# Transformer block: four gated mixing branches followed by a gated feed-forward layer

A Trainium2 kernel in raw Bass, and a series of changes to it. Each change is traced through the code, then its result is given.

The kernel takes a 1024 by 1024 activation through a modulated norm, one convolution and three attention branches, a gated output projection with residual, a second norm and a feed-forward layer. Five engine programs run side by side and are ordered only by counting semaphores. The sync engine streams weight tiles into two `raw` slots; the scalar engine writes a high half, the Pool subtracts it to get the low half, and the tensor engine forms each weight product from three matmuls (`product`). PSUM is addressed as eight banks of `ps`, reused by every phase, and buffers such as `sig`, `prj`, `h_tmp`, `z` and `x1` are passed from phase to phase behind counts such as `s_z`, `s_zf`, `s_h` and `s_w_lo`.

## The inputs

The reference program's inputs, by name, type and shape:

~~~text
x: float32 [1, 1024, 1024]
c: float32 [1, 1024]
w_ada: float32 [1, 1024, 6144]
b_ada: float32 [1, 6144]
norm_g: float32 [1, 4, 1024]
w_in: float32 [1, 1024, 6856]
conv_w: float32 [1, 3, 256]
fox_bias: float32 [1, 4]
swa_sinks: float32 [1, 4]
w_branch: float32 [1, 4, 256, 1024]
w_o: float32 [1, 1024, 1024]
w_gate: float32 [1, 1024, 2816]
w_up: float32 [1, 1024, 2816]
w_down: float32 [1, 2816, 1024]
~~~

## The kernel

This version passes the check below. Parts that the changes do not touch are left out, as marked.

~~~python
from contextlib import ExitStack, contextmanager
import concourse.bass as bass
from concourse import mybir
F32 = mybir.dt.float32
F32R = mybir.dt.float32r
BF16 = mybir.dt.bfloat16
ALU = mybir.AluOpType
ACT = mybir.ActivationFunctionType
P = 128
D = 1024
L = 1024
KT = D // P
TT = L // P
HALF = 512
HD = 64
HEADS = 4
BW = 256
BT = BW // P
FF = -(-8 * D // (3 * 256)) * 256
FT = FF // P
FG = FT // 2
TOPK = min(256, L // 4)
KB0 = TOPK // P
WINDOW = 128
EPS = 1e-6
SCORE_ROUNDS, SWA_ROUNDS = 3, (5, 7)
BIG = 1e30
TAKEN = -3e38
VD, VF, VS, VWI, VFF = 0, 64, 320, 448, 452
VN = 456
T_IDX, T_CONV, T_FOX, T_SWA, T_AFS = 0, 3, 9, 13, 16
T_DSA = T_AFS + 3 * KT
T_GD = T_DSA + 2
T_WO = T_GD + KT
T_FFN = T_WO + KT
GT = (KT + BT) * P
FFN_AT = (0, 1, 3, 5)
FFN_AHEAD = ((1,), (2, 3), (4, 5), (6,))
WO_BANK = (0, 2, 4, 6, 2, 0, 4, 6)
NORM_BANK = (0, 4, 6, 2, 0, 2, 4, 6)
WO_TOGETHER = 3
FFN_FIRST = (0, 1, 3, 5, 2, 4)
ADA_LATE = [(chunk, k) for k in range(KT) for chunk in (2, 3, 4)] + [(2, KT)] + [(5, k) for k in range(KT + 1)]
ADA_G1, ADA_ALL = 2 * KT + 3 * KT + 1, 2 * KT + 4 * KT + 2
ADA_CUT = (0, 4, 8, 12, 16, 20, 25, 29, 34)
U_FOX, U_SWA, U_DSA = 0, HEADS * TT, HEADS * TT + TT
O_FOX, O_SWA, O_DSA = 0, 2 * TT, 3 * TT
MIX0 = 1
class Order:
    def __init__(self, eng, sem):
        self.eng, self.sem, self.base, self.k = eng, sem, 0, 0
    def mark(self, ins):
        ins.then_inc(self.sem, 1)
        self.k += 1
    def wait(self):
        self.eng.wait_ge(self.sem, self.base + self.k)
    def then_wait(self, ins):
        self.mark(ins)
        self.wait()
    @contextmanager
    def loop(self, n, per):
        start = self.base + self.k
        with self.eng.Fori(0, n) as i:
            self.base, self.k = start + i * per, 0
            yield i
            assert self.k == per, (self.k, per)
        self.base, self.k = start + n * per, 0
def build(nc, x, w_z, w_v, w_gates, w_o, w_ffn, w_ada, cols, rows, per_head, consts, window_bias, distance, out):
    with ExitStack() as ctx:
        def sb(name, shape, dt=F32):
            return ctx.enter_context(nc.sbuf_tensor(name, shape, dt))
        def sem(name):
            return ctx.enter_context(nc.semaphore(name))
# ... lines 74 to 107 left out
        ps = ctx.enter_context(nc.psum_tensor("ps", [P, 8, HALF], F32))
        ya_dram = nc.dram_tensor("ya_dram", (P, BT, L), F32, kind="Internal").ap()
        key_dram = nc.dram_tensor("key_dram", (HD, 2, L), F32, kind="Internal").ap()
        mix_dram = nc.dram_tensor("mix_dram", (P, KT, L), F32, kind="Internal").ap()
# ... lines 112 to 140 left out
        act2 = [sig, prj]
        def y_hi(buf):
            return y_t[:, buf, 0]
        def y_lo(buf):
            return y_t[:, buf, 1]
        vw = y_t[:, :, :, :, :].rearrange("p a b c n -> p (a b c n)")
# ... lines 147 to 167 left out
        def lo_halves(T):
            return 2 * sum(t < T for t in stack_order)
# ... lines 170 to 262 left out
        def group_bank(u):
            return ps[:, 2 + group_of(u)[0] % 2, :]
# ... lines 265 to 271 left out
        def window_cols(ap, b):
            v = ap.rearrange("p (h n) -> p h n", h=HEADS)
            return v[:, :, P:2 * P] if b == 0 else v
        def logits_ps(u):
            return ps[:, 4 + 2 * (u % 2):6 + 2 * (u % 2), :].rearrange("p a n -> p (a n)")
# ... lines 277 to 283 left out
        def o_banks(t):
            return ps[:, WO_BANK[t]:WO_BANK[t] + 2, :]
        def stack_scale(T):
            return HD ** -0.5 if stacks[T][0] == "q" and T >= T_FOX else 1.0
        def stack_parts(T):
            _, hi, lo = stacks[T]
            return list(zip(rows_of, hi, lo))
        def score_units(n):
            every = [(b, h) for b in range(KB0, TT) for h in range(HEADS)]
            last = 2 * (T_FOX - T_CONV) - 5
            upto = [len(every) * max(m, 0) // last for m in range(last + 1)] + [len(every)] * 5
            return [(i, *every[i]) for i in range(upto[n - 1] if n else 0, upto[n])]
        def gate_tiles(T):
            return T_AFS <= T < T_DSA or T_GD <= T < T_WO
        def width(T):
            return GT if gate_tiles(T) else D
# ... lines 300 to 303 left out
        def _(sp):
# ... lines 305 to 307 left out
            def ada_load(n, chunk, k):
                if n >= 3:
                    sp.wait_ge(s_ada_used, n - 2)
                src = w_ada[chunk, k] if k < KT else rows[chunk // 3:chunk // 3 + 1, :].partition_broadcast(P)
                sp.dma_start(ada_raw[n % 3], src).then_inc(s_ada[n % 3], 16)
            def tile_load(T, src, i=0, step=0):
                if T >= 2:
                    sp.wait_ge(s_w_lo, T - 1 + i * step)
                sp.dma_start(raw[:, T % 2, 0:src.shape[-1]], src).then_inc(s_raw[T % 2], 16)
            def x_load(t):
                sp.dma_start(xs[:, t], x[t * P:(t + 1) * P, :]).then_inc(s_xt[t], 16)
            for chunk in range(2):
                for k in range(KT):
# ... lines 321 to 343 left out
            for ch in range(BT):
                sp.dma_start(ya_back[:, ch], ya_dram[:, ch, :]).then_inc(s_ya_in, 16)
            with sp.Fori(0, 3 * KT // 2 - 1) as i:
                for j in range(2):
                    tile_load(T_AFS + 2 + j, w_gates[i * 2 + (2 + j)], i, 2)
            tile_load(T_DSA, w_z[T_AFS])
            tile_load(T_DSA + 1, w_z[T_AFS + 1])
            for dt in range(KT):
                sp.wait_ge(s_mix, MIX0 + 2 * (2 * KT + dt + 1))
                sp.dma_start(mix_dram[:, dt, :], z[:, dt]).then_inc(s_spill, 16)
            sp.dma_start(region_d[:, :], distance).then_inc(s_table, 16)
            for j in range(2):
                tile_load(T_GD + j, w_gates[3 * KT + j])
            sp.wait_ge(s_of, O_DSA + TT)
            sp.wait_ge(s_spill, 16 * KT)
            for dt in range(KT):
                sp.dma_start(z[:, dt], mix_dram[:, dt, :]).then_inc(s_refill, 16)
            for row in range(2):
                sp.dma_start(g_row[row], rows[2 + row:3 + row, :].partition_broadcast(P)).then_inc(s_rows, 16)
            for k in range(KT):
                for late in range(ADA_CUT[k], ADA_CUT[k + 1]):
                    ada_load(2 * KT + late, *ADA_LATE[late])
                T = T_GD + 2 + k
                tile_load(T, w_gates[3 * KT + T - T_GD] if T < T_WO else w_o[T - T_WO])
            for T in range(T_WO + 2, T_FFN):
                tile_load(T, w_o[T - T_WO])
            sp.wait_ge(s_mod, 4)
            sp.wait_ge(s_g_row, 2)
            for t in range(TT):
                sp.dma_start(x1[:, t], x[t * P:(t + 1) * P, :]).then_inc(s_xt[t], 16)
            for j, m in enumerate(FFN_FIRST):
                tile_load(T_FFN + j, w_ffn[m])
            with sp.Fori(1, FG) as i:
                for j in range(6):
                    tile_load(T_FFN + j, w_ffn[i * 6 + j], i, 6)
            for t in range(TT):
                sp.wait_ge(s_final, t + 1)
                sp.dma_start(out[t * P:(t + 1) * P, :], x1[:, t]).then_inc(s_out, 16)
            sp.wait_ge(s_out, 16 * TT)
        @block.tensor
        def _(pe):
            def product(o, a_hi, a_lo, m_hi, m_lo, first, last):
                pe.matmul(o, a_hi, m_hi, start=first, stop=False)
                pe.matmul(o, a_hi, m_lo, start=False, stop=False)
                return pe.matmul(o, a_lo, m_hi, start=False, stop=last)
            def tile_half(o, slot, half, k0=0, n=KT, m_hi=h_hi, m_lo=h_lo, read=None, between=None):
                for k in range(n):
                    w = slice((k0 + k) * P, (k0 + k + 1) * P)
                    c = slice(half * HALF, (half + 1) * HALF)
                    mm = product(o, w_t[:, slot, 0, w], w_t[:, slot, 1, w], m_hi[:, k, c], m_lo[:, k, c],
                                 k == 0, k == n - 1)
                    if read is not None:
                        mm.then_inc(read, 1)
                    if between is not None:
                        between(k)
                return mm
            def turn_x(t):
                pe.wait_ge(s_norm, t + 1)
                if t >= 2:
                    pe.wait_ge(s_hval, 2 * (t - 1))
                for k in range(KT):
                    mm = pe.transpose(ps[:, 2 * (t % 2) + k // 4, (k % 4) * P:(k % 4 + 1) * P],
                                      xs[:, t, k * P:(k + 1) * P], ident)
                mm.then_inc(s_ht, 1)
            def norm_x1(t):
                pe.wait_ge(s_norm, TT + t + 1)
                for k in range(KT):
                    mm = pe.matmul(ps[:, NORM_BANK[t] + k // 4, (k % 4) * P:(k % 4 + 1) * P],
                                   x1[:, t, k * P:(k + 1) * P], diag[:, t % 2, :], start=True, stop=True)
                mm.then_inc(s_ht, 1)
            pe.wait_ge(s_pack, 48)
            for c in range(2):
                pe.wait_ge(s_ada_used, (c + 1) * KT)
                for k in range(KT):
                    mm = pe.matmul(ps[:, 5, c * KT + k:c * KT + k + 1], ada_sum1[:, c, k * P:(k + 1) * P],
                                   ones[:, 0:1], start=True, stop=True)
            mm.then_inc(s_mod, 1)
            def token_major(t):
                pe.wait_ge(s_h, 2 * (t + 1))
                if t >= 2:
                    pe.wait_ge(s_vn, t - 1)
                c = slice(t * P, (t + 1) * P)
                for k in range(KT):
                    if t == 0 and k == KT // 2:
                        pe.wait_ge(s_vw_lo[1], 1)
                    mm = product(ps[:, 4 + t % 2, 0:VN], h_hi[:, k, c], h_lo[:, k, c], vw_hi[:, k, :],
                                 vw_lo[:, k, :], k == 0, k == KT - 1)
                mm.then_inc(s_v, 1)
            for t in range(2):
                turn_x(t)
            pe.wait_ge(s_vw_lo[0], 1)
            pe.wait_ge(s_mod, 2)
            for t in range(2, TT):
                turn_x(t)
# ... lines 438 to 440 left out
            def z_half(T, half):
# ... lines 442 to 444 left out
                if e >= 2:
                    pe.wait_ge(s_zf, e - 1)
                if T - 1 in stacks:
                    pe.wait_ge(s_z_lo, lo_halves(T - 1) + half + 1)
                tile_half(ps[:, half, :], T % 2, half).then_inc(s_z, 1)
            def z_group(T0, n):
                for T in range(T0, T0 + n):
                    z_half(T, 0)
                    z_half(T, 1)
            def wo_part(t, half, k):
                hi, lo = wo_at[k]
                tok, c = slice(t * P, (t + 1) * P), slice(half * HALF, (half + 1) * HALF)
                mm = product(ps[:, WO_BANK[t] + half, :], h_hi[:, k, tok], h_lo[:, k, tok], hi[:, c], lo[:, c],
                             k == 0, k == KT - 1)
                if k == KT - 1:
                    mm.then_inc(s_z, 1)
            def wo_tokens(t):
                for half in range(2):
                    for k in range(KT):
                        wo_part(t, half, k)
            def second_values_read(t):
                pe.wait_ge(s_hval, 2 * TT + t + 1)
                pe.wait_ge(s_hval_act, t + 1)
            def stack_product(o, Tq, keys_of, head, q, k):
                i = head % 2
                keys, keys_lo = keys_of
                queries = stacks[Tq][1][i]
                pe.matmul(o, queries[:, q], keys[i][:, k], start=True, stop=False)
                return pe.matmul(o, queries[:, q], keys_lo[i][:, k], start=False, stop=True)
# ... lines 474 to 560 left out
            def turn_out(u):
                g, _, last = group_of(u)
                if not last:
                    return
                pe.wait_ge(s_y_tok, g + 1)
# ... lines 566 to 569 left out
            def attention(u0, n):
                end = u0 + n
                logits(u0)
                logits(u0 + 1)
                for u in range(u0, end):
                    if u + 2 < end:
                        logits(u + 2)
                    turn(u)
                    if u - 2 >= u0:
                        turn_out(u - 2)
                    if u > u0:
                        values(u - 1)
                turn_out(end - 2)
                values(end - 1)
                turn_out(end - 1)
            z_group(T_FOX, 2)
            forget_sums(0)
            z_group(T_FOX + 2, 2)
            pe.wait_ge(s_forget, 2)
            pe.wait_ge(s_moved[T_FOX], 32)
            pe.wait_ge(s_moved[T_FOX + 2], 32)
            pe.wait_ge(s_lo_odd, 32)
            pe.wait_ge(s_lo_even, 16)
            attention(U_FOX, 2 * TT)
            pe.wait_ge(s_pt, 2 * TT)
            z_group(T_SWA, 1)
            forget_sums(2)
            z_group(T_SWA + 1, 2)
            pe.wait_ge(s_forget, 4)
            pe.wait_ge(s_zf, 2 * T_AFS)
            pe.wait_ge(s_moved[T_FOX + 1], 32)
            pe.wait_ge(s_moved[T_FOX + 3], 32)
            pe.wait_ge(s_lo_odd, 64)
            pe.wait_ge(s_lo_even, 32)
            attention(U_FOX + 2 * TT, 2 * TT + TT)
            pe.wait_ge(s_pt, U_DSA)
            pe.wait_ge(s_of, O_DSA)
            def gate_tile(T, buf, i=0, read=None, between=None):
                pe.wait_ge(s_w_lo, i * 2 + (T + 1))
                for half in range(2):
                    pe.wait_ge(s_zf, i * 4 + (2 * T + half - 1))
                    tile_half(ps[:, half, :], T % 2, half, read=read if half else None,
                              between=None if half else between)
                    tile_half(ps[:, 2 + half, :], T % 2, half, KT, BT, y_hi(buf), y_lo(buf)).then_inc(s_z, 1)
            def gate_pairs(T0, buf, n=KT // 2):
                with pe.Fori(0, n) as i:
                    for j in range(2):
                        gate_tile(T0 + j, buf, i)
            pe.wait_ge(s_ya, 1)
            gate_pairs(T_AFS, 0)
            gate_pairs(T_AFS + KT, 1)
            pe.wait_ge(s_ys, 1)
            gate_pairs(T_AFS + 2 * KT, 0)
            z_group(T_DSA, T_GD - T_DSA)
            pe.wait_ge(s_moved[T_DSA], 32)
            pe.wait_ge(s_key_in, 64)
            attention(U_DSA, HEADS * TT)
            pe.wait_ge(s_pt, U_DSA + HEADS * TT)
            pe.wait_ge(s_of, O_DSA + TT)
            gate_pairs(T_GD, 1, KT // 2 - 1)
            gate_tile(T_WO - 2, 1)
            def row_sums(j):
                for c in range(2):
                    mm = pe.matmul(ps[:, 4 + 2 * j + c, :], ones, ada_sum2[:, 3 * j, c * HALF:(c + 1) * HALF],
                                   start=True, stop=True)
                mm.then_inc(s_row_sums, 1)
            pe.wait_ge(s_ada_used, ADA_G1)
            row_sums(0)
            def column_sums(k):
                for c in range(2):
                    mm = pe.matmul(ps[:, 7, c * KT + k:c * KT + k + 1], ada_sum2[:, 1 + c, k * P:(k + 1) * P],
                                   ones[:, 0:1], start=True, stop=True)
                if k == KT - 1:
                    mm.then_inc(s_mod, 1)
            gate_tile(T_WO - 1, 1, read=s_h_read, between=column_sums)
            for k in range(KT):
                pe.wait_ge(s_w_lo, T_WO + k + 1)
                pe.wait_ge(s_mix_lo, k + 1)
                if k == 0:
                    pe.wait_ge(s_g_row, 1)
                    for half in range(2):
                        wo_part(2, half, k)
                    for half in range(2):
                        pe.wait_ge(s_zf, 2 * T_WO - 1 + half)
                        for t in range(2):
                            wo_part(t, half, k)
                else:
                    for t in range(WO_TOGETHER):
                        for half in range(2):
                            wo_part(t, half, k)
                if k == KT // 2:
                    pe.wait_ge(s_ada_used, ADA_ALL)
                    pe.wait_ge(s_mod, 4)
                    row_sums(1)
            pe.wait_ge(s_g_row, 2)
            pe.wait_ge(s_mod, 4)
            wo_tokens(3)
            norm_x1(0)
            pe.wait_ge(s_x1, 2)
            wo_tokens(4)
            pe.wait_ge(s_x1, 3)
            norm_x1(1)
            pe.wait_ge(s_x1, 4)
            norm_x1(2)
            second_values_read(0)
            wo_tokens(5)
            pe.wait_ge(s_x1, 5)
            norm_x1(3)
            second_values_read(1)
            wo_tokens(6)
            pe.wait_ge(s_x1, 6)
            norm_x1(4)
            second_values_read(2)
            wo_tokens(7)
# ... lines 684 to 687 left out
            def ffn_half(i, j, half):
                f, up = j // 2, j % 2
                if f:
                    pe.wait_ge(s_a if up else s_silu2, i * 4 + (half + 1))
                tile_half(ps[:, 2 * up + half, :], (T_FFN + j) % 2, half).then_inc(s_z, 1)
            def first_half(j, half):
                up, n = j % 2, 2 * half + j // 2
# ... lines 695 to 701 left out
                for k in range(KT):
                    w = slice(k * P, (k + 1) * P)
                    mm = product(ps[:, 2 * up + n % 2, :], hi[:, w], lo[:, w], h_hi[:, k, c], h_lo[:, k, c],
                                 k == 0, k == KT - 1)
                mm.then_inc(s_z, 1)
            def ffn_weights(i, j):
                pe.wait_ge(s_w_lo, i * 6 + (T_FFN + FFN_AT[j] + 1))
            def ffn_down(i, first=False):
                for q in range(2 * TT):
# ... lines 711 to 713 left out
                    if q == TT:
                        pe.wait_ge(s_a_lo, 4 if first else i * 4 + 4)
                    if not first:
                        pe.wait_ge(s_yf, i * 16 + (q - 3))
                    elif q >= 4:
# ... lines 719 to 726 left out
            second_values_read(4)
            pe.wait_ge(s_h, 3 * TT)
            first_half(0, 0)
            pe.wait_ge(s_x1, 8)
# ... lines 731 to 734 left out
            for j in range(2, 4):
                pe.wait_ge(s_w_lo, T_FFN + j + 1)
                first_half(j, 0)
            pe.wait_ge(s_h, 4 * TT)
            for j in range(4):
                first_half(j, 1)
# ... lines 741 to 750 left out
        def _(act):
            order = Order(act, act_order)
            def split_hi(T, i=0, step=0, n=None):
                act.wait_ge(s_raw[T % 2], 16 * (T // 2 + 1) + i * (8 * step))
                if T >= 2:
                    act.wait_ge(s_z, 2 * (T - 1) + i * (2 * step))
                n = n or width(T)
                act.activation(w_t[:, T % 2, 0, 0:n], raw[:, T % 2, 0:n], ACT.Copy).then_inc(s_w_hi, 1)
            def z_half(T, half):
# ... lines 760 to 762 left out
                if T in stacks:
# ... lines 764 to 768 left out
                    for rows_, dst, _ in stack_parts(T):
                        ins = act.activation(dst[rows_, c], ps[rows_, half, :], ACT.Copy, scale=stack_scale(T))
                    ins.then_inc(s_zf, 1)
                    return
                if T == T_CONV + 4 and half == 0:
# ... lines 774 to 776 left out
                dst, scale = z_dest(T, half)
                act.activation(dst, ps[:, half, :], ACT.Copy, scale=scale).then_inc(s_zf, 1)
            def z_group(T0, n):
                for T in range(T0, T0 + n):
                    z_half(T, 0)
                    z_half(T, 1)
# ... lines 783 to 791 left out
            def square_sum(src, col, squares):
                order.then_wait(act.activation(squares, src, ACT.Square, accum_out=stat[:, col:col + 1]))
            def banks(b):
                return ps[:, b:b + 2, :].rearrange("p a n -> p (a n)")
            def roots(c0, c1, s):
                act.activation(root[:, c0:c1], stat[:, c0:c1], ACT.Sqrt, scale=1.0 / D,
                               bias=eps[:, 0:1]).then_inc(s, 1)
# ... lines 799 to 801 left out
            def vw_hi_half(i):
                act.wait_ge(s_rawv[i], 16)
                act.activation(vw_hi_flat[:, vw_half[i]], raw_v[:, vw_half[i]], ACT.Copy).then_inc(s_vw_hi, 1)
            def x_root(t):
                act.wait_ge(s_xt[t], 16)
                square_sum(xs[:, t], t, banks(6))
                roots(t, t + 1, s_root)
            def v_out(t):
                act.wait_ge(s_v, t + 1)
                act.activation(vn[:, t, :], ps[:, 4 + t % 2, 0:VN], ACT.Copy).then_inc(s_vn, 1)
# ... lines 812 to 865 left out
            def attention(u0, n):
                end = u0 + n
                exponentials(u0)
                for u in range(u0, end):
                    kind, b, h = units[u]
                    if u + 1 < end:
                        exponentials(u + 1)
                    act.wait_ge(s_t, u + 1)
                    if u >= u0 + 2:
                        act.wait_ge(s_pv, u - 1)
                    bank = ps[:, 0:2, :].rearrange("p a n -> p (a n)")
                    if kind == "swa":
                        dst, src = window_cols(pt[u % 2], b), window_cols(bank, b)
                    else:
                        dst, src = pt[u % 2][:, 0:(b + 1) * P], bank[:, 0:(b + 1) * P]
                    act.activation(dst, src, ACT.Copy).then_inc(s_pt, 1)
                    if u >= u0 + 2:
                        group_hi(u - 2)
                group_hi(end - 2)
                group_hi(end - 1)
# ... lines 886 to 890 left out
            act.activation(y_hi(0), ya_back[:, :, :], ACT.Copy).then_inc(s_ya_hi, 1)
            def gate_tile(T, m, i=0, halves=(0, 1)):
                for half in halves:
                    act.wait_ge(s_z, i * 4 + (2 * T + half + 1))
                    act.wait_ge(s_mix, i * 4 + (MIX0 + m + half))
                    act.activation(sig, ps[:, half, :], ACT.Sigmoid)
                    act.activation(prj, ps[:, 2 + half, :], ACT.Copy).then_inc(s_zf, 1)
            def gate_pairs(T0, m0, n=KT // 2):
                with act.Fori(0, n) as i:
                    for j in range(2):
                        split_hi(T0 + j + 1, i, 2, GT)
                        gate_tile(T0 + j, m0 + 2 * j, i)
            def wo_hi(k):
                T = T_WO + k
                act.wait_ge(s_raw[T % 2], 16 * (T // 2 + 1))
                if 2 <= k < 4:
                    act.wait_ge(s_z, 2 * T_WO)
                if k >= 4:
                    act.wait_ge(s_mix_lo, 2 * (k - 4) + 1)
                act.activation(wo_at[k][0], raw[:, T % 2, 0:D], ACT.Copy).then_inc(s_w_hi, 1)
            def mix_hi(dt):
                act.wait_ge(s_mix, MIX0 + 6 * KT + 2 * (dt + 1))
                act.wait_ge(s_h_read, dt + 1)
                act.activation(h_hi[:, dt], z[:, dt], ACT.Copy).then_inc(s_mix_hi, 1)
            gate_pairs(T_AFS, 0)
            act.activation(y_hi(0), y_s, ACT.Copy).then_inc(s_ys_hi, 1)
# ... lines 917 to 920 left out
            gate_pairs(T_GD, 6 * KT, KT // 2 - 1)
            split_hi(T_WO - 1, n=GT)
            gate_tile(T_WO - 2, 8 * KT - 4)
            wo_hi(0)
            wo_hi(1)
            gate_tile(T_WO - 1, 8 * KT - 2, halves=(0,))
            for k in range(4):
                mix_hi(k)
            gate_tile(T_WO - 1, 8 * KT - 2, halves=(1,))
            wo_hi(2)
            for k in range(4, KT - 1):
# ... lines 932 to 936 left out
            def first_split(j):
                T = T_FFN + j
                act.wait_ge(s_raw[T % 2], 16 * (T // 2 + 1))
                if j >= 2:
                    act.wait_ge(s_z, 2 * T_FFN)
                dst = w_t[:, T % 2, 0, 0:D] if j < 2 else wide_a[:, 2 * (j - 2)] if j < 4 else y_hi(1)[:, j - 4, :]
                act.activation(dst, raw[:, T % 2, 0:D], ACT.Copy).then_inc(s_w_hi, 1)
            first_split(0)
            first_split(1)
            def o_root(t):
                act.wait_ge(s_z, 2 * (T_WO + t + 1))
                square_sum(o_banks(t).rearrange("p a (b n) -> p a b n", b=2), TT + t, waste)
                roots(TT + t, TT + t + 1, s_oroot)
            def x1_root(t):
                act.wait_ge(s_x1, t + 1)
                square_sum(x1[:, t].rearrange("p (a b n) -> p a b n", a=2, b=2), 2 * TT + t, waste)
                roots(2 * TT + t, 2 * TT + t + 1, s_root)
            def h_values(t):
                act.wait_ge(s_ht, TT + t + 1)
                act.wait_ge(s_h, 2 * (TT + t))
                for kk in range(KT // 2, KT):
                    ins = act.activation(h_tmp[:, kk * P:(kk + 1) * P],
                                         ps[:, NORM_BANK[t] + 1, (kk - KT // 2) * P:(kk - KT // 2 + 1) * P],
                                         ACT.Identity, scale=mod_col[:, 3, kk:kk + 1], bias=mod_col[:, 2, kk:kk + 1])
                ins.then_inc(s_hval_act, 1)
            def second_h(t):
                h_values(t)
                h_hi_part(2 * (TT + t))
                h_hi_part(2 * (TT + t) + 1)
            o_root(0)
            for t in range(1, WO_TOGETHER):
                o_root(t)
                x1_root(t - 1)
            x1_root(WO_TOGETHER - 1)
            for t, turned in ((3, (0,)), (4, (1, 2)), (5, (3,)), (6, (4,))):
                o_root(t)
                for u in turned:
                    second_h(u)
                x1_root(t)
            o_root(7)
            second_h(5)
            x1_root(7)
            first_split(2)
            second_h(6)
            first_split(3)
            second_h(7)
            def ffn_group(i, last):
                def split(m):
                    T = T_FFN + m
                    act.wait_ge(s_raw[T % 2], 16 * (T // 2 + 1) + i * 48)
                    if m in (2, 4):
                        dst = y_hi(1)[:, m // 2 - 1, :]
                    else:
                        j = {0: 0, 1: 1, 3: 2, 5: 3, 6: 4}[m]
                        act.wait_ge(s_z, i * 8 + (2 * (T_FFN + j) - 2))
                        dst = w_t[:, (T_FFN + j) % 2, 0, 0:D]
                    act.activation(dst, raw[:, T % 2, 0:D], ACT.Copy).then_inc(s_w_hi, 1)
                for j in range(4):
                    for m in FFN_AHEAD[j]:
                        if m < 6 or not last:
                            split(m)
                    f, up = j // 2, j % 2
                    for half in range(2):
                        n = 2 * f + half
                        c = slice(half * HALF, (half + 1) * HALF)
                        if up:
                            act.wait_ge(s_a, i * 4 + (n + 1))
                            act.activation(y_hi(0)[:, f, c], act2[half], ACT.Copy).then_inc(s_a_hi, 1)
                        else:
                            act.wait_ge(s_z, i * 8 + (2 * (T_FFN + j) + half + 1))
                            if n == 0:
                                act.wait_ge(s_h, 4 * TT)
                            if f:
                                act.wait_ge(s_a_lo, i * 4 + (half + 1))
                            act.activation(act2[half], ps[:, half, :], ACT.Silu).then_inc(s_silu2, 1)
            for n in range(4):
                act.wait_ge(s_z, 2 * T_FFN + 2 * n + 1)
                if n == 0:
                    act.wait_ge(s_h, 4 * TT)
                if n >= 2:
                    act.wait_ge(s_a_lo, n - 1)
                act.activation(act2[n % 2], ps[:, n % 2, :], ACT.Silu).then_inc(s_silu2, 1)
                if n < 2:
                    first_split(4 + n)
                if n == 3:
                    T = T_FFN + 6
                    act.wait_ge(s_raw[T % 2], 16 * (T // 2 + 1))
                    act.activation(w_t[:, T % 2, 0, 0:D], raw[:, T % 2, 0:D], ACT.Copy).then_inc(s_w_hi, 1)
                act.wait_ge(s_a, n + 1)
                act.activation(y_hi(0)[:, n % 2, n // 2 * HALF:(n // 2 + 1) * HALF], act2[n % 2],
                               ACT.Copy).then_inc(s_a_hi, 1)
            with act.Fori(1, FG - 1) as i:
                ffn_group(i, False)
            ffn_group(FG - 1, True)
            for t in range(TT):
                act.wait_ge(s_yf, 16 * (FG - 1) + 2 * (t + 1))
                square_sum(z[:, t], t, banks(0))
                roots(t, t + 1, s_yroot)
        @block.gpsimd
        def _(pool):
            order = Order(pool, pool_order)
            pool.memset(eps[:, :], EPS).then_inc(s_mix, 1)
            def split_lo(T, i=0, step=0, n=None):
                n = n or width(T)
                pool.wait_ge(s_w_hi, T + 1 + i * step)
                pool.tensor_tensor(w_t[:, T % 2, 1, 0:n], raw[:, T % 2, 0:n],
                                   w_t[:, T % 2, 0, 0:n].bitcast(F32), ALU.subtract).then_inc(s_w_lo, 1)
            def h_lo_part(v):
                pool.wait_ge(s_h_hi, v + 1)
                t, kh = (v // 2) % TT, v % 2
                at = (slice(None), slice(4 * kh, 4 * kh + 4), slice(t * P, (t + 1) * P))
                pool.tensor_tensor(h_lo[at], h_tmp[:, kh * HALF:(kh + 1) * HALF].rearrange("p (k n) -> p k n", k=4),
                                   h_hi[at].bitcast(F32), ALU.subtract).then_inc(s_h, 1)
            part = vw_half[0]
            pool.wait_ge(s_vw_hi, 1)
# ... lines 1052 to 1058 left out
            def stack_moves(T):
                kind, hi, lo = stacks[T]
                if kind == "k":
                    pool.wait_ge(s_zf, 2 * T + 2)
                    moves = [(hi[i], hi[i], i) for i in range(2)]
                else:
# ... lines 1065 to 1068 left out
            def lo_moves(pair):
                T = T_FOX + 2 + pair
# ... lines 1071 to 1080 left out
            for T in range(1, T_AFS + 1):
# ... lines 1082 to 1084 left out
                if T - 1 in (T_FOX + 2, T_FOX + 3):
                    lo_moves(T - 1 - T_FOX - 2)
            def gate_tile(T, dt, first, i=0):
                for half in range(2):
                    c = slice(half * HALF, (half + 1) * HALF)
                    pool.wait_ge(s_zf, i * 4 + (2 * T + half + 1))
                    mix = z[:, i * 2 + dt, c]
                    if first:
                        pool.tensor_tensor(mix, sig, prj, ALU.mult).then_inc(s_mix, 1)
                    else:
                        order.then_wait(pool.tensor_tensor(sig, sig, prj, ALU.mult))
                        pool.tensor_tensor(mix, mix, sig, ALU.add).then_inc(s_mix, 1)
            def gate_pairs(T0, first, n=KT // 2):
                with order.loop(n, 0 if first else 4) as i:
                    for j in range(2):
                        split_lo(T0 + j + 1, i, 2, GT)
                        gate_tile(T0 + j, j, first, i)
            def wo_lo(k):
                T = T_WO + k
                hi, lo = wo_at[k]
                pool.wait_ge(s_w_hi, T + 1)
                if k >= 4:
                    pool.wait_ge(s_mix_lo, 2 * (k - 4) + 2)
                pool.tensor_tensor(lo, raw[:, T % 2, 0:D], hi.bitcast(F32), ALU.subtract).then_inc(s_w_lo, 1)
# ... lines 1109 to 1136 left out
            def first_split_lo(j):
                T = T_FFN + j
# ... lines 1139 to 1160 left out
            T = T_FFN + 6
# ... lines 1162 to 1164 left out
            def ffn_group(i, last):
                def split(m):
                    T = T_FFN + m
# ... lines 1168 to 1187 left out
            for t in range(TT - 1):
                pool.wait_ge(s_y_norm, t + 1)
                pool.tensor_tensor(x1[:, t], x1[:, t], z[:, t], ALU.add).then_inc(s_final, 1)
        @block.vector
        def _(dve):
# ... lines 1193 to 1205 left out
            def normed_x(t):
                dve.wait_ge(s_root, t + 1)
                order.then_wait(dve.reciprocal(rstd[:, t:t + 1], root[:, t:t + 1]))
                dve.tensor_scalar(xs[:, t], xs[:, t], rstd[:, t:t + 1], None, ALU.mult).then_inc(s_norm, 1)
            dve.wait_ge(s_silu, 1)
            for chunk in range(2):
# ... lines 1212 to 1214 left out
            def mod_columns(at, i, g):
                dve.tensor_tensor(mod_col[:, i, :], at[:, 0:KT], bias_col[i], ALU.add)
                order.then_wait(dve.tensor_tensor(mod_col[:, i + 1, :], at[:, KT:2 * KT], bias_col[i + 1], ALU.add))
                return dve.scalar_tensor_tensor(mod_col[:, i + 1, :], mod_col[:, i + 1, :], 1.0, g, ALU.add, ALU.mult)
            dve.wait_ge(s_mod, 1)
            mod_columns(ps[:, 5, :], 0, g0_col).then_inc(s_mod, 1)
            dve.wait_ge(s_mod, 2)
            def make_diag(t, col):
                if t >= 2:
                    dve.wait_ge(s_ht, TT + t - 1)
                dve.tensor_scalar(diag[:, t % 2, :], ident, rstd[:, col:col + 1], None, ALU.mult) \
                   .then_inc(s_norm, 1)
            def h_values(count, i):
                dve.wait_ge(s_ht, count + 1)
                for kh in range(2 if count < TT else 1):
                    v = 2 * count + kh
                    if v >= 2:
                        dve.wait_ge(s_h, v - 1)
                    bank = (2 * (count % 2) if count < TT else NORM_BANK[count - TT]) + kh
                    for k in range(4):
# ... lines 1235 to 1258 left out
            def stack_lo_half(T, half):
                c = slice(half * HALF, (half + 1) * HALF)
                dve.wait_ge(s_zf, 2 * T + half + 1)
                if T == T_FOX + 1 and half == 0:
                    dve.wait_ge(s_moved[T_FOX], 32)
# ... lines 1264 to 1267 left out
            def stack_lo(T):
                for half in range(2):
                    stack_lo_half(T, half)
# ... lines 1271 to 1303 left out
            for c in range(BT):
                dve.wait_ge(s_zf, 2 * (T_CONV + 2 * c + 2))
                dve.tensor_tensor(conv_z[:, 2:L + 2], z[:, 2 * c], z[:, 2 * c + 1], ALU.mult).then_inc(s_prod, 1)
                dve.wait_ge(s_prod, c + 1)
                order.wait()
                order.then_wait(dve.tensor_scalar(pt[c], conv_z[:, 0:L], conv_w[:, c, 0:1], None, ALU.mult))
                for k in (1, 2):
                    order.then_wait(dve.scalar_tensor_tensor(pt[c], conv_z[:, k:L + k], conv_w[:, c, k:k + 1],
                                                             pt[c], ALU.mult, ALU.add))
            for c in range(BT):
                dve.wait_ge(s_zf, 2 * (T_CONV + 5 + c))
                dve.tensor_tensor(pt[c], pt[c], z[:, 2 * c], ALU.mult).then_inc(s_conv, 1)
            def forget_spread(h0):
                for j in range(2):
                    spread = lg[j].rearrange("p (t n) -> p t n", t=TT)
                    dve.tensor_tensor(spread, upper.unsqueeze(1).broadcast_to((P, TT, P)),
                                      fe[:, :, h0 + j:h0 + j + 1].broadcast_to((P, TT, P)), ALU.mult) \
                       .then_inc(s_fu, 1)
# ... lines 1322 to 1374 left out
            def biased(u):
# ... lines 1376 to 1381 left out
                if kind == "swa":
# ... lines 1383 to 1391 left out
                    order.then_wait(dve.tensor_tensor(mx[:, s, :], mx[:, s, :], sinks, ALU.max))
                    order.then_wait(dve.tensor_scalar(neg[:, s, :], mx[:, s, :], -1.0, None, ALU.mult))
                    dve.tensor_tensor(sink_e[:, u % 4, :], sinks, neg[:, s, :], ALU.add).then_inc(s_neg, 1)
                    return
# ... lines 1396 to 1400 left out
                dve.wait_ge(s_lg, u + 1)
                dve.tensor_scalar(neg[:, s, 0:1], mx[:, s, 0:1], -1.0, None, ALU.mult).then_inc(s_neg, 1)
            def attention(u0, n):
                end = u0 + n
                dsa = units[u0][0] == "dsa"
                if dsa:
                    dsa_bias(u0)
                biased(u0)
                for u in range(u0, end):
                    if u + 1 < end:
                        if dsa:
                            dsa_bias(u + 1)
                        biased(u + 1)
                    if u >= u0 + 2:
                        group_norm(u - 2)
                    if u >= u0 + 3:
                        group_lo(u - 3)
                group_norm(end - 2)
                group_lo(end - 3)
                group_norm(end - 1)
                group_lo(end - 2)
                group_lo(end - 1)
# ... lines 1423 to 1448 left out
            def g_rows(j):
                dve.wait_ge(s_row_sums, j + 1)
                sums = ps[:, 4 + 2 * j:6 + 2 * j, :].rearrange("p a n -> p (a n)")
                dve.tensor_tensor(g_row[j], sums, g_row[j], ALU.mult).then_inc(s_g_row, 1)
            g_rows(0)
            dve.wait_ge(s_mod, 3)
            mod_columns(ps[:, 7, :], 2, g2_col).then_inc(s_mod, 1)
            for dt in range(KT):
                dve.wait_ge(s_mix_hi, dt + 1)
                dve.tensor_tensor(h_lo[:, dt], z[:, dt], h_hi[:, dt].bitcast(F32), ALU.subtract).then_inc(s_mix_lo, 1)
            g_rows(1)
            dve.wait_ge(s_g_row, 2)
            def residual(t):
                dve.wait_ge(s_oroot, t + 1)
                dve.wait_ge(s_xt[t], 32)
                c, o = TT + t, o_banks(t).rearrange("p a n -> p (a n)")
                order.then_wait(dve.reciprocal(rstd[:, c:c + 1], root[:, c:c + 1]))
                order.then_wait(dve.scalar_tensor_tensor(o, o, rstd[:, c:c + 1], g_row[0], ALU.mult, ALU.mult))
                dve.tensor_tensor(x1[:, t], o, x1[:, t], ALU.add).then_inc(s_x1, 1)
            def second_norm(t):
                dve.wait_ge(s_root, TT + t + 1)
                c = 2 * TT + t
                order.then_wait(dve.reciprocal(rstd[:, c:c + 1], root[:, c:c + 1]))
                make_diag(t, c)
# ... lines 1473 to 1491 left out
            def y_norm(t):
                dve.wait_ge(s_yroot, t + 1)
                order.then_wait(dve.reciprocal(rstd[:, t:t + 1], root[:, t:t + 1]))
                dve.scalar_tensor_tensor(z[:, t], z[:, t], rstd[:, t:t + 1], g_row[1], ALU.mult, ALU.mult) \
                   .then_inc(s_y_norm, 1)
# ... lines 1497 to 1515 left out
            dve.wait_ge(s_final, TT - 1)
            dve.tensor_tensor(x1[:, TT - 1], x1[:, TT - 1], z[:, TT - 1], ALU.add).then_inc(s_final, 1)
def _host():
    import numpy as np
# ... lines 1520 to 1529 left out
def kernel(x, c, w_ada, b_ada, norm_g, w_in, conv_w, fox_bias, swa_sinks, w_branch, w_o, w_gate, w_up, w_down):
# ... lines 1531 to 1541 left out
    def span(a, n=P):
        return list(range(a, a + n))
    def tile(w, columns):
        return w[:, columns].reshape(-1, P, len(columns)).transpose(1, 0, 2).reshape(P, -1)
# ... lines 1546 to 1568 left out
    def column(v):
        return v.reshape(KT, P).T
# ... lines 1571 to 1582 left out
    for name, a in feeds.items():
        a = np.ascontiguousarray(a)
        arrays[f"in_{name}"] = a
        args[name] = nc.dram_tensor(f"in_{name}", a.shape, mybir.dt.from_np(a.dtype), kind="ExternalInput").ap()
    args["out"] = nc.dram_tensor("out", (L, D), F32, kind="ExternalOutput").ap()
# ... lines 1588 to 1591 left out
~~~

## The check

Each version is built for the chip and then run in the instruction-level simulator with its race detector on. The run must end, and the outputs must be finite and agree with the reference within bounds. A version can fail by a data race (a PSUM bank conflict among them), a semaphore race, a deadlock, NaN or inf, wrong values, a read of memory that it has not written, or a refusal by the build. The simulator fills memory that was never written with NaN and refuses most reads of bytes that still belong to an earlier tile.

## Change 1, to the kernel above

This one passes the check and is taken as given; a later change starts from it.

~~~diff
--- before.py
+++ after.py
@@ -367,10 +367,12 @@
                 tile_load(T, w_gates[3 * KT + T - T_GD] if T < T_WO else w_o[T - T_WO])
             for T in range(T_WO + 2, T_FFN):
                 tile_load(T, w_o[T - T_WO])
-            sp.wait_ge(s_mod, 4)
-            sp.wait_ge(s_g_row, 2)
-            for t in range(TT):
-                sp.dma_start(x1[:, t], x[t * P:(t + 1) * P, :]).then_inc(s_xt[t], 16)
+                if T == T_WO + 5:
+                    sp.wait_ge(s_mod, 4)
+                    sp.wait_ge(s_g_row, 2)
+                if T >= T_WO + 5:
+                    for t in range(TT)[(T - T_WO - 5) * 3:(T - T_WO - 4) * 3]:
+                        sp.dma_start(x1[:, t], x[t * P:(t + 1) * P, :]).then_inc(s_xt[t], 16)
             for j, m in enumerate(FFN_FIRST):
                 tile_load(T_FFN + j, w_ffn[m])
             with sp.Fori(1, FG) as i:
~~~

## Change 2, on top of change 1

~~~diff
--- before.py
+++ after.py
@@ -375,7 +375,7 @@
                         sp.dma_start(x1[:, t], x[t * P:(t + 1) * P, :]).then_inc(s_xt[t], 16)
             for j, m in enumerate(FFN_FIRST):
                 tile_load(T_FFN + j, w_ffn[m])
-            with sp.Fori(1, FG) as i:
+            with sp.Fori(0, FG) as i:
                 for j in range(6):
                     tile_load(T_FFN + j, w_ffn[i * 6 + j], i, 6)
             for t in range(TT):
~~~

The change starts the sync engine's loop over later `w_ffn` groups at 0 instead of 1, after the `FFN_FIRST` loads. Two things are to be checked: whether the `s_w_lo` wait in `tile_load` holds each refill until the previous tile in that `raw` slot has been split, and whether the tile in `raw` at each `s_raw` count is the `w_ffn` tile its consumer expects.

`tile_load` waits for `s_w_lo` at `T - 1 + i * step` and then fills `raw[:, T % 2]`; `T - 1` is the count left by the split of tile `T - 2`, the slot's previous occupant. The `FFN_FIRST` loads are tiles 58 to 63 with waits 57 to 62. The loop then begins with `i = 0`, `j = 0`: T is 58 again, its wait is 57, and the count has already reached 62. The occupant of slot 0 is tile 62, whose split brings the count to 63.

The sync engine thus issues the reload straight after tile 63, with nothing showing that tile 62's load has landed. Two DMAs on one queue are not ordered in their writes (the Trainium skill, "DMA: Bandwidth & Descriptors"), so two writes of `raw` slot 0 race.

The contents are wrong as well. The reload brings `w_ffn[0]` as the 33rd load of slot 0, while the scalar engine's first feed-forward group, at `n == 3`, waits for 16 * (64 // 2 + 1), 33 loads, to split `w_ffn[6]`. That fault needs the reload to have landed, so the race is met first.

Verdict: it fails with a data race.

Result: the version failed with a data race.

~~~text
RaceCondition: Single-core race (core 0)
WRITE(raw) without proper synchronization with prior op WRITE(raw) that updates s_raw0 to 512, but this WRITE only waited on s_raw0 >= 496. Both are SDMA packets (numbered per (queue, engine) ring, over the whole run, in the order their producers registered them): prior is packets on HWDGE queue of SP (qSPDynamicHW) engines 0,1,2,3,4,5,6,7,8,9,10,11,12,13,14,15 (#159 on engine 0); current is packets on HWDGE queue of SP (qSPDynamicHW) engines 0,1,2,3,4,5,6,7,8,9,10,11,12,13,14,15 (#161 on engine 0): same ring (engine 0), but no packet from #159 up to (not including) #161 carries DMB or WB, and [cut]
[cut]
~~~

## Change 3, to the kernel above

This one passes the check and is taken as given; a later change starts from it.

~~~diff
--- before.py
+++ after.py
@@ -386,7 +386,7 @@
                 pe.matmul(o, a_hi, m_hi, start=first, stop=False)
                 pe.matmul(o, a_hi, m_lo, start=False, stop=False)
                 return pe.matmul(o, a_lo, m_hi, start=False, stop=last)
-            def tile_half(o, slot, half, k0=0, n=KT, m_hi=h_hi, m_lo=h_lo, read=None, between=None):
+            def tile_half(o, slot, half, k0=0, n=KT, m_hi=h_hi, m_lo=h_lo, read=None):
                 for k in range(n):
                     w = slice((k0 + k) * P, (k0 + k + 1) * P)
                     c = slice(half * HALF, (half + 1) * HALF)
@@ -394,8 +394,6 @@
                                  k == 0, k == n - 1)
                     if read is not None:
                         mm.then_inc(read, 1)
-                    if between is not None:
-                        between(k)
                 return mm
             def turn_x(t):
                 pe.wait_ge(s_norm, t + 1)
@@ -604,12 +602,11 @@
             attention(U_FOX + 2 * TT, 2 * TT + TT)
             pe.wait_ge(s_pt, U_DSA)
             pe.wait_ge(s_of, O_DSA)
-            def gate_tile(T, buf, i=0, read=None, between=None):
+            def gate_tile(T, buf, i=0, read=None):
                 pe.wait_ge(s_w_lo, i * 2 + (T + 1))
                 for half in range(2):
                     pe.wait_ge(s_zf, i * 4 + (2 * T + half - 1))
-                    tile_half(ps[:, half, :], T % 2, half, read=read if half else None,
-                              between=None if half else between)
+                    tile_half(ps[:, half, :], T % 2, half, read=read if half else None)
                     tile_half(ps[:, 2 + half, :], T % 2, half, KT, BT, y_hi(buf), y_lo(buf)).then_inc(s_z, 1)
             def gate_pairs(T0, buf, n=KT // 2):
                 with pe.Fori(0, n) as i:
@@ -635,28 +632,21 @@
                 mm.then_inc(s_row_sums, 1)
             pe.wait_ge(s_ada_used, ADA_G1)
             row_sums(0)
-            def column_sums(k):
-                for c in range(2):
+            for c in range(2):
+                for k in range(KT):
                     mm = pe.matmul(ps[:, 7, c * KT + k:c * KT + k + 1], ada_sum2[:, 1 + c, k * P:(k + 1) * P],
                                    ones[:, 0:1], start=True, stop=True)
-                if k == KT - 1:
-                    mm.then_inc(s_mod, 1)
-            gate_tile(T_WO - 1, 1, read=s_h_read, between=column_sums)
+            mm.then_inc(s_mod, 1)
+            gate_tile(T_WO - 1, 1, read=s_h_read)
             for k in range(KT):
                 pe.wait_ge(s_w_lo, T_WO + k + 1)
                 pe.wait_ge(s_mix_lo, k + 1)
                 if k == 0:
+                    pe.wait_ge(s_zf, 2 * T_WO)
                     pe.wait_ge(s_g_row, 1)
+                for t in range(WO_TOGETHER):
                     for half in range(2):
-                        wo_part(2, half, k)
-                    for half in range(2):
-                        pe.wait_ge(s_zf, 2 * T_WO - 1 + half)
-                        for t in range(2):
-                            wo_part(t, half, k)
-                else:
-                    for t in range(WO_TOGETHER):
-                        for half in range(2):
-                            wo_part(t, half, k)
+                        wo_part(t, half, k)
                 if k == KT // 2:
                     pe.wait_ge(s_ada_used, ADA_ALL)
                     pe.wait_ge(s_mod, 4)
@@ -975,8 +965,8 @@
                 x1_root(t)
             o_root(7)
             second_h(5)
+            first_split(2)
             x1_root(7)
-            first_split(2)
             second_h(6)
             first_split(3)
             second_h(7)
~~~

## Change 4, on top of change 3

This one passes the check and is taken as given; a later change starts from it.

~~~diff
--- before.py
+++ after.py
@@ -367,10 +367,12 @@
                 tile_load(T, w_gates[3 * KT + T - T_GD] if T < T_WO else w_o[T - T_WO])
             for T in range(T_WO + 2, T_FFN):
                 tile_load(T, w_o[T - T_WO])
-            sp.wait_ge(s_mod, 4)
-            sp.wait_ge(s_g_row, 2)
-            for t in range(TT):
-                sp.dma_start(x1[:, t], x[t * P:(t + 1) * P, :]).then_inc(s_xt[t], 16)
+                if T == T_WO + 5:
+                    sp.wait_ge(s_mod, 4)
+                    sp.wait_ge(s_g_row, 2)
+                if T >= T_WO + 5:
+                    for t in range(TT)[(T - T_WO - 5) * 3:(T - T_WO - 4) * 3]:
+                        sp.dma_start(x1[:, t], x[t * P:(t + 1) * P, :]).then_inc(s_xt[t], 16)
             for j, m in enumerate(FFN_FIRST):
                 tile_load(T_FFN + j, w_ffn[m])
             with sp.Fori(1, FG) as i:
@@ -386,7 +388,7 @@
                 pe.matmul(o, a_hi, m_hi, start=first, stop=False)
                 pe.matmul(o, a_hi, m_lo, start=False, stop=False)
                 return pe.matmul(o, a_lo, m_hi, start=False, stop=last)
-            def tile_half(o, slot, half, k0=0, n=KT, m_hi=h_hi, m_lo=h_lo, read=None):
+            def tile_half(o, slot, half, k0=0, n=KT, m_hi=h_hi, m_lo=h_lo, read=None, between=None):
                 for k in range(n):
                     w = slice((k0 + k) * P, (k0 + k + 1) * P)
                     c = slice(half * HALF, (half + 1) * HALF)
~~~

## Change 5, on top of change 4

~~~diff
--- before.py
+++ after.py
@@ -388,7 +388,7 @@
                 pe.matmul(o, a_hi, m_hi, start=first, stop=False)
                 pe.matmul(o, a_hi, m_lo, start=False, stop=False)
                 return pe.matmul(o, a_lo, m_hi, start=False, stop=last)
-            def tile_half(o, slot, half, k0=0, n=KT, m_hi=h_hi, m_lo=h_lo, read=None, between=None):
+            def tile_half(o, slot, half, k0=0, n=KT, m_hi=h_hi, m_lo=h_lo, read=None):
                 for k in range(n):
                     w = slice((k0 + k) * P, (k0 + k + 1) * P)
                     c = slice(half * HALF, (half + 1) * HALF)
@@ -644,11 +644,17 @@
                 pe.wait_ge(s_w_lo, T_WO + k + 1)
                 pe.wait_ge(s_mix_lo, k + 1)
                 if k == 0:
-                    pe.wait_ge(s_zf, 2 * T_WO)
                     pe.wait_ge(s_g_row, 1)
-                for t in range(WO_TOGETHER):
                     for half in range(2):
-                        wo_part(t, half, k)
+                        wo_part(2, half, k)
+                    for half in range(2):
+                        pe.wait_ge(s_zf, 2 * T_WO - 1 + half)
+                        for t in range(2):
+                            wo_part(t, half, k)
+                else:
+                    for t in range(WO_TOGETHER):
+                        for half in range(2):
+                            wo_part(t, half, k)
                 if k == KT // 2:
                     pe.wait_ge(s_ada_used, ADA_ALL)
                     pe.wait_ge(s_mod, 4)
~~~

The change removes `between` from `tile_half` and, at `k == 0`, issues `wo_part` for token tile 2 first, then tiles 0 and 1 behind a per-half `s_zf` wait. Two things are to be checked: whether each per-half `s_zf` count covers the last gate tile's reads of the `ps` banks then written, and whether `s_g_row` 1 covers all earlier reads of banks 4 and 5.

`wo_part(t, half, 0)` writes bank `WO_BANK[t] + half`, so half 0 of tiles 0 and 1 takes banks 0 and 2, and half 1 takes banks 1 and 3. For tile 49 the scalar engine's `gate_tile` reads `ps[:, half, :]`, then `ps[:, 2 + half, :]`, and the second read raises `s_zf` to 2 * 49 + half + 1: 99, then 100. Its queue is strict FIFO (the Trainium skill, "PSUM — Partial Sum Buffer"). The waits `2 * T_WO - 1 + half` are 99 and 100, so each pair of banks is read before it is written.

Tile 2 takes banks 4 and 5. `row_sums(0)` filled them; `g_rows(0)` reads both and raises `s_g_row` to 1. The last `gate_tile` already waited for `s_zf` 98, and the scalar engine's remaining gate reads use banks 0 to 3, so `s_g_row` 1 is enough. The operands stand behind `s_w_lo` 51 and `s_mix_lo` 1. `s_g_row` 1 and `s_zf` 100 rest on matmuls issued earlier, so no wait closes a circle.

Verdict: it passes the check.

Result: the version passed the check.

## Change 6, to the kernel above

~~~diff
--- before.py
+++ after.py
@@ -394,8 +394,6 @@
                                  k == 0, k == n - 1)
                     if read is not None:
                         mm.then_inc(read, 1)
-                    if between is not None:
-                        between(k)
                 return mm
             def turn_x(t):
                 pe.wait_ge(s_norm, t + 1)
@@ -635,13 +633,12 @@
                 mm.then_inc(s_row_sums, 1)
             pe.wait_ge(s_ada_used, ADA_G1)
             row_sums(0)
-            def column_sums(k):
-                for c in range(2):
+            for c in range(2):
+                for k in range(KT):
                     mm = pe.matmul(ps[:, 7, c * KT + k:c * KT + k + 1], ada_sum2[:, 1 + c, k * P:(k + 1) * P],
                                    ones[:, 0:1], start=True, stop=True)
-                if k == KT - 1:
-                    mm.then_inc(s_mod, 1)
-            gate_tile(T_WO - 1, 1, read=s_h_read, between=column_sums)
+            mm.then_inc(s_mod, 1)
+            gate_tile(T_WO - 1, 1, read=s_h_read)
             for k in range(KT):
                 pe.wait_ge(s_w_lo, T_WO + k + 1)
                 pe.wait_ge(s_mix_lo, k + 1)
~~~

The change drops the `between` callback from the body of `tile_half`, keeping the parameter, and issues all column sums before the last `gate_tile`. Two things are to be checked: whether `ps` bank 7 is free and the `ada_sum2` chunks are complete when the column sums run, and whether the `between` keyword that `gate_tile` still passes is accepted with no call relying on the callback.

The sums follow `pe.wait_ge(s_pt, U_DSA + HEADS * TT)`, 72, one count per attention unit. Each of those copies waits on `s_t` for the unit's turned weights, so the logits that odd units held in banks 6 and 7 are spent. The waits that now come after the sums are `s_w_lo` 50, a Pool split, and `s_zf` 97, the scalar engine's read of banks 0 and 2; neither concerns bank 7. It is free, and `row_sums(1)` reuses it only behind `s_mod` 4. `ADA_G1` is 16 + 24 + 1 = 41, which covers all 24 loads of chunks 2, 3 and 4, so slots 1 and 2 of `ada_sum2` are complete.

`tile_half` still declares `between=None`, so the keyword `gate_tile` passes binds, and the last call hands over only `read=s_h_read`. The increment of `s_mod` to 3 still sits on the sixteenth sum. Matmuls end in program order (the Trainium skill, "TensorE: Matmul & The Clock Gate"), so `mod_columns` reads sixteen finished columns and nothing needs the callback.

Verdict: it passes the check.

Result: the version passed the check.
